# A change to a kernel

A Trainium2 kernel in Tile. Each change is traced through the code before it is run; then its result is given, and at the end why.

## The inputs

From the reference program:

~~~python
D_MODEL = 1024
BATCH = 1
SEQ = 512
DEPTH = 2
N_EVEN = (DEPTH + 1) // 2
N_ODD = DEPTH // 2
ATTN_HEADS = 4
QK_DIM = 64
V_DIM = 2 * QK_DIM
ATTN_WIDTH = ATTN_HEADS * V_DIM
Q_BLOCK = 128
LRU_WIDTH = D_MODEL // 2
LRU_HEADS = 4
LRU_HEAD_DIM = LRU_WIDTH // LRU_HEADS
CONV_WIDTH = 4
LRU_C = 8.0
LRU_MIN_RAD = 0.9
LRU_MAX_RAD = 0.999
Q_COLS = ATTN_HEADS * 2 * QK_DIM
K_COLS = ATTN_HEADS * 2 * QK_DIM
V_COLS = ATTN_WIDTH
IN_COLS = Q_COLS + K_COLS + V_COLS + 2 * LRU_WIDTH
MIX_WIDTH = ATTN_WIDTH + LRU_WIDTH
FOURIER_GROUPS = 4
FOURIER_GROUP_DIM = D_MODEL // FOURIER_GROUPS
D_FF = -(-8 * D_MODEL // (3 * 256)) * 256
EPS = 1e-6
kernel_name = 'hybrid_diffattn_rglru_fnet_encoder'
_drawn_inputs = setup_inputs
def setup_inputs(seed: int = 0) -> dict:
    key = jax.random.key(seed)
    ks = jax.random.split(key, 24)
    f32 = jnp.float32
    D = D_MODEL
    nrm = lambda k, shape, s: jax.random.normal(k, shape, f32) * s
    gain = lambda k, shape: 1.0 + 0.05 * jax.random.normal(k, shape, f32)
    rad2 = jax.random.uniform(ks[20], (N_EVEN, 2, LRU_WIDTH), f32,
                              LRU_MIN_RAD ** 2, LRU_MAX_RAD ** 2)
    a0 = jnp.sqrt(rad2)
    return {
        'x': jax.random.normal(ks[0], (BATCH, SEQ, D), f32),
        'ln_mix_pre': gain(ks[1], (DEPTH, D)),
        'ln_mix_post': gain(ks[2], (DEPTH, D)),
        'ln_ffn_pre': gain(ks[3], (DEPTH, D)),
        'ln_ffn_post': gain(ks[4], (DEPTH, D)),
        'w_in': nrm(ks[5], (N_EVEN, D, IN_COLS), D ** -0.5),
        'w_mix_out': nrm(ks[6], (N_EVEN, MIX_WIDTH, D), MIX_WIDTH ** -0.5),
        'lambda_q1': nrm(ks[7], (N_EVEN, QK_DIM), 0.1),
        'lambda_k1': nrm(ks[8], (N_EVEN, QK_DIM), 0.1),
        'lambda_q2': nrm(ks[9], (N_EVEN, QK_DIM), 0.1),
        'lambda_k2': nrm(ks[10], (N_EVEN, QK_DIM), 0.1),
        'attn_subln': gain(ks[11], (N_EVEN, V_DIM)),
        'conv_w': nrm(ks[12], (N_EVEN, CONV_WIDTH, LRU_WIDTH), CONV_WIDTH ** -0.5),
        'conv_b': nrm(ks[13], (N_EVEN, LRU_WIDTH), 0.01),
        'lru_w_a': nrm(ks[14], (N_EVEN, 2, LRU_HEADS, LRU_HEAD_DIM, LRU_HEAD_DIM), LRU_HEAD_DIM ** -0.5),
        'lru_b_a': nrm(ks[15], (N_EVEN, 2, LRU_WIDTH), 0.01),
        'lru_w_i': nrm(ks[16], (N_EVEN, 2, LRU_HEADS, LRU_HEAD_DIM, LRU_HEAD_DIM), LRU_HEAD_DIM ** -0.5),
        'lru_b_i': nrm(ks[17], (N_EVEN, 2, LRU_WIDTH), 0.01),
        'lru_lambda': jnp.log(a0) - jnp.log1p(-a0),
        'w_fourier_out': nrm(ks[18], (N_ODD, D, D), D ** -0.5),
        'w_ffn_gate': nrm(ks[19], (DEPTH, D, D_FF), D ** -0.5),
        'w_ffn_up': nrm(ks[21], (DEPTH, D, D_FF), D ** -0.5),
        'w_ffn_down': nrm(ks[22], (DEPTH, D_FF, D), D_FF ** -0.5),
    }
def setup_inputs(seed=0):
    import zlib
    import numpy as np
    out = dict(_drawn_inputs(seed))
    spreads = {}
    factors = {'lambda_q2': 5.371,
     'lambda_k2': 26.618,
     'lru_b_a': 51.938,
     'lru_b_i': 31.575,
     'lambda_q1': 64.0,
     'lambda_k1': 64.0}
    for name, (base, spread) in spreads.items():
        noise = np.random.default_rng([zlib.crc32(name.encode()), seed]).standard_normal(out[name].shape)
        drawn = base * np.exp(spread * noise) if base else spread * noise
        out[name] = __import__('jax').numpy.asarray(drawn.astype(out[name].dtype))
    for name, factor in factors.items():
        out[name] = (out[name] * factor).astype(out[name].dtype)
    return out
~~~

## The kernel

This version passes the check below.

~~~python
import math
from contextlib import ExitStack
import numpy as np
import concourse.bass as bass
import concourse.tile as tile
from concourse import mybir
from concourse._compat import with_exitstack
from concourse.masks import make_identity
F32 = mybir.dt.float32
F32R = mybir.dt.float32r
AF = mybir.ActivationFunctionType
ALU = mybir.AluOpType
AX = mybir.AxisListType
P = 128
D = 1024
S = 512
NT = S // P
KD = D // P
DFF = 2816
NF = DFF // P
HEADS = 4
QK = 64
EPS = 1e-6
LAM_INIT = 0.2
LRU_C = 8.0
NTILE = 33
NRAW = 3
LO_POOL = ()
HI_DVE = (4,5,6)
@with_exitstack
def encoder_kernel(
    ctx: ExitStack,
    tc: tile.TileContext,
    x, ln_mix_pre, ln_mix_post, ln_ffn_pre, ln_ffn_post, w_in, w_mix_out,
    lambda_q1, lambda_k1, lambda_q2, lambda_k2, attn_subln, conv_w, conv_b,
    lru_w_a, lru_b_a, lru_w_i, lru_b_i, lru_lambda, w_fourier_out,
    w_ffn_gate, w_ffn_up, w_ffn_down, alibi, dft_pos, dft_ch,
    out,
):
    nc = tc.nc
    V, A, G, T = nc.vector, nc.scalar, nc.gpsimd, nc.tensor
    const = ctx.enter_context(tc.tile_pool(name="const", bufs=1))
    xpool = ctx.enter_context(tc.tile_pool(name="xpool", bufs=1))
    hpool = ctx.enter_context(tc.tile_pool(name="hpool", bufs=1))
    gpool = ctx.enter_context(tc.tile_pool(name="gpool", bufs=2))
    raws = ctx.enter_context(tc.tile_pool(name="raws", bufs=NRAW))
    tiles = ctx.enter_context(tc.tile_pool(name="tiles", bufs=NTILE))
    small = ctx.enter_context(tc.tile_pool(name="small", bufs=8))
    dram = ctx.enter_context(tc.tile_pool(name="dram", bufs=1, space=bass.MemoryType.DRAM))
    psum = ctx.enter_context(tc.tile_pool(name="psum", bufs=8, space=bass.MemoryType.PSUM))
    uid = [0]
    def nm(s):
        uid[0] += 1
        return f"{s}_{uid[0]}"
    def tile1k(name, dtype=F32):
        return tiles.tile([P, 1024], dtype, name=nm(name), tag="t")
    def pair(name, dtype=F32):
        t_ = tile1k(name, dtype)
        return t_[:, 0:S], t_[:, S:2 * S]
    def bank(name):
        return psum.tile([P, S], F32, name=nm(name), tag="ps")
    def sm(name, n=1):
        return small.tile([P, n], F32, name=nm(name), tag=f"sm{n}")
    def f(ap):
        return ap.bitcast(F32)
    def order_after(ins, others):
        for b in others:
            tc.add_manual_dep(
                ins.ins, b.ins.name,
                mybir.DependencyInfo(mybir.DependencyClass.NoSync, mybir.DependencyReason.DATA),
                reason="order",
            )
    sets = {"name": None, "prev": [], "cur": []}
    def act(out_, in_, func, name, **kw):
        ins = A.activation(out_, in_, func, **kw)
        if sets["name"] != name:
            sets.update(name=name, prev=sets["cur"], cur=[])
        order_after(ins, sets["prev"])
        sets["cur"].append(ins)
        return ins
    def split(hi, lo, src, hi_eng=A, lo_eng=V):
        c = A.copy(hi, src) if hi_eng is A else hi_eng.tensor_copy(hi, src)
        lo_eng.tensor_tensor(out=lo, in0=src, in1=f(hi), op=ALU.subtract)
        return c
    def mm3(ps, l, r, start, stop, **kw):
        T.matmul(ps, lhsT=l[0], rhs=r[0], start=start, stop=False, **kw)
        T.matmul(ps, lhsT=l[0], rhs=r[1], start=False, stop=False, **kw)
        T.matmul(ps, lhsT=l[1], rhs=r[0], start=False, stop=stop, **kw)
    def gbc(ap, l, name, eng=G, after=None):
        g = gpool.tile([P, D], F32, name=nm(name), tag="g")
        d = eng.dma_start(g, ap[l:l + 1, :].broadcast_to([P, D]))
        if after is not None:
            order_after(d, [after])
        return g
    xt = [xpool.tile([P, D], F32, name=f"x{t}", tag=f"x{t}") for t in range(NT)]
    def load_x(t, n=1):
        for i in range(n):
            sl = slice(i * D // n, (i + 1) * D // n)
            nc.sync.dma_start(xt[t][:, sl], x[t * P:(t + 1) * P, sl])
    load_x(0, 2)
    grow = tile1k("grow")[0:1, :]
    nc.scalar.dma_start(grow, ln_mix_pre[0:1, :])
    units = []
    def unit_cols(ap, c0):
        return ("c", ap[:, c0:c0 + 256].rearrange("(kt p) f -> p kt f", p=P))
    def unit_rows(ap, r0):
        return ("r", ap[r0:r0 + 256, :].rearrange("(kt p) f -> p kt f", p=P))
    for u in (4, 5, 6, 7, "lru", 0, 2, 1, 3, 8, 9):
        if u == "lru":
            units.append(("l", None))
        else:
            units.append(unit_cols(w_in, u * 256))
    for u in (0, 2, 3, 1):
        units.append(unit_rows(w_mix_out, u * 256))
    def ffn_units(l):
        for u in range(NF // 2):
            units.append(unit_cols(w_ffn_gate[l], u * 256))
            units.append(unit_cols(w_ffn_up[l], u * 256))
        for u in range(NF // 2):
            units.append(unit_rows(w_ffn_down[l], u * 256))
    ffn_units(0)
    wfold = dram.tile([D, D], F32, name="wfold")
    wlast = dram.tile([P, D], F32, name="wlast")
    for u in range(4):
        units.append(unit_rows(wfold, u * 256))
    ffn_units(1)
    prepped = {}
    emitted = [0]
    consumed = [0]
    def prep_half(after=()):
        i = emitted[0]
        if i >= len(units):
            return
        kind, ap = units[i]
        halves = prepped.setdefault(i, [])
        h = len(halves)
        raw = raws.tile([P, 1024], F32, name=nm("raw"), tag="raw")
        if kind == "c":
            nc.sync.dma_start(raw.rearrange("p (k c) -> p k c", c=256), ap[:, 4 * h:4 * h + 4, :])
        elif kind == "r":
            nc.sync.dma_start(raw, ap[:, h, :])
        else:
            nc.sync.dma_start(raw.rearrange("p (dh j) -> p dh j", j=P),
                              (lru_w_a, lru_w_i)[h].rearrange("d h i j -> i (d h) j"))
        hi, lo = tile1k("whi", F32R), tile1k("wlo", F32R)
        order_after(split(hi, lo, raw, hi_eng=V if i in HI_DVE else A, lo_eng=G if i in LO_POOL else V), after)
        halves.append((hi, lo))
        if h:
            emitted[0] += 1
    rowx = {}
    def row_index(name, base, first):
        ix = const.tile([P, 1], mybir.dt.int32, name="ix" + name)
        G.iota(ix, pattern=[[0, 1]], base=base, channel_multiplier=-1)
        G.memset(ix[0:1, :], first)
        rowx[name] = bass.IndirectOffsetOnAxis(ap=ix, axis=0)
    def gather(tile_, rows_, ix):
        G.indirect_dma_start(out=tile_, out_offset=None, in_=rows_, in_offset=ix)
    def fold_w(g):
        a, b, c = (tile1k("fold") for _ in range(3))
        nc.sync.dma_start(a, w_fourier_out[g * 256:g * 256 + P, :])
        gather(b, w_fourier_out, rowx["w%d" % g])
        G.memset(b[0:1, :], 0.0)
        V.tensor_tensor(out=c, in0=a, in1=b, op=ALU.add)
        V.tensor_tensor(out=a, in0=a, in1=b, op=ALU.subtract)
        for z, w in enumerate((c, a)):
            G.dma_start(wfold[g * 256 + z * P:g * 256 + (z + 1) * P, :], w)
    def fold_last():
        a, b = tile1k("fold"), tile1k("fold", F32R)
        G.memset(a, 0.0)
        for q in range(3):
            nc.sync.dma_start(a[32 * q:32 * q + 4, :], w_fourier_out.rearrange("(g j) d -> g j d", j=256)[:, P, :])
        A.copy(b, a)
        V.tensor_tensor(out=b[32:64, :], in0=a[32:64, :], in1=f(b[32:64, :]), op=ALU.subtract)
        G.dma_start(wlast, f(b))
    def prep_one(after=()):
        prep_half(after)
        prep_half(after)
    last_unit = [len(units)]
    def next_unit(ahead=3):
        i = consumed[0]
        consumed[0] += 1
        while emitted[0] <= i + ahead and emitted[0] < last_unit[0]:
            prep_one()
        return prepped.pop(i)
    def wcol(unit, kt, c0, n):
        hi, lo = unit[kt // 4]
        o = (kt % 4) * 256 + c0
        return hi[:, o:o + n], lo[:, o:o + n]
    ident = const.tile([P, P], F32, name="ident")
    make_identity(nc, ident)
    junk = const.tile([P, S], F32, name="junk")
    for g in range(4):
        row_index("w%d" % g, g * 256 + 256, g * 256)
    row_index("c", 256, 0)
    row_index("d", P, P)
    row_index("oc", S, 256)
    row_index("od", 384, 384)
    mhalf = const.tile([P, 4], F32, name="mhalf")
    V.memset(mhalf, -0.5)
    RD = 1.0 / math.sqrt(D)
    def inv_rms(ssa, ssb):
        m0, m, r = sm("m"), sm("m"), sm("r")
        V.tensor_scalar(out=m0, in0=ssa, scalar1=EPS, scalar2=None, op0=ALU.add)
        V.tensor_tensor(out=m, in0=ssb, in1=m0, op=ALU.add)
        G.tensor_tensor(out=r, in0=m, in1=mhalf[:, 0:1], op=ALU.pow)
        return r
    def pre_stats(t, junk, after=None):
        ss = [sm("ss"), sm("ss")]
        for h in range(2):
            a = A.activation(junk[h], xt[t][:, h * S:(h + 1) * S], AF.Square, scale=RD, accum_out=ss[h])
            if after is not None:
                order_after(a, [after])
        return inv_rms(ss[0], ss[1])
    hn = {}
    def new_hn():
        hn["hi"] = hpool.tile([P, KD, S], F32R, name=nm("hnhi"), tag="hnhi")
        hn["lo"] = hpool.tile([P, KD, S], F32R, name=nm("hnlo"), tag="hnlo")
    def hns(kt, c0=0, n=S):
        return hn["hi"][:, kt, c0:c0 + n], hn["lo"][:, kt, c0:c0 + n]
    xn = {}
    def pre_norm(t, g, after=None):
        xs_ = pair("xn")
        r = pre_stats(t, xs_, after)
        for h in range(2):
            sl = slice(h * S, (h + 1) * S)
            V.scalar_tensor_tensor(out=xs_[h], in0=xt[t][:, sl], scalar=r, in1=g[h] if isinstance(g, list) else g[:, sl], op0=ALU.mult, op1=ALU.mult)
        xn[t] = xs_
    def turn_x(t):
        for h, xh in enumerate(xn.pop(t)):
            pt = bank("pT")
            for k in range(4):
                T.transpose(pt[:, k * P:(k + 1) * P], xh[:, k * P:(k + 1) * P], ident)
            dst = slice(t * P, (t + 1) * P)
            pv = pt.rearrange("p (k c) -> p k c", c=P)
            split(hn["hi"][:, h * 4:h * 4 + 4, dst], hn["lo"][:, h * 4:h * 4 + 4, dst], pv)
    def post_norm_a(ps, g):
        ys = pair("y")
        ss = [sm("ss"), sm("ss")]
        for h in range(2):
            V.tensor_tensor(out=ys[h], in0=ps[h], in1=g[:, h * S:(h + 1) * S], op=ALU.mult)
            sq[0] = A.activation(junk, ps[h], AF.Square, scale=RD, accum_out=ss[h])
        return ys, ss
    sq = [None]
    def post_norm_b(t, ys, ss):
        r = inv_rms(*ss)
        for h in range(2):
            sl = slice(h * S, (h + 1) * S)
            V.scalar_tensor_tensor(out=xt[t][:, sl], in0=ys[h], scalar=r, in1=xt[t][:, sl], op0=ALU.mult, op1=ALU.add)
    def post_norm(t, ps, g):
        post_norm_b(t, *post_norm_a(ps, g))
    def proj_tok(ks, lhs, chunk, tail, finish, late=None, hook=None, spare=False):
        ps = [[bank("pj"), bank("pj")] for _ in range(NT)]
        nk = len(ks)
        ws = {}
        ls = {}
        def part(t, h, i):
            if i not in ls:
                ls[i] = lhs(ks[i])
            if i not in ws:
                if not spare:
                    ls[i + 1] = lhs(ks[i + 1])
                ws[i], ws[i + 1] = next_unit(3 if i + 2 < nk else 2)
            mm3(ps[t][h], [a[:, t * P:(t + 1) * P] for a in ls[i]],
                [b[:, h * S:(h + 1) * S] for b in ws[i]], i == 0, i == nk - 1)
        def chunks(ts):
            for i0 in range(0, nk - tail, chunk):
                for t in ts:
                    for i in range(i0, i0 + chunk):
                        for h in range(2):
                            part(t, h, i)
                        if hook:
                            hook()
        chunks(range(NT - spare))
        for t in range(NT):
            seq = [(h, i) for h in range(2) for i in range(nk - tail, nk)]
            if spare and t == 0:
                seq.sort(key=lambda hi: hi[1] == nk - 1)
            for n, (h, i) in enumerate(seq):
                part(t, h, i)
                if hook:
                    hook()
                if late and t >= 2 and n == tail - 1:
                    late(t - 2)
            finish(t, ps[t])
            if spare and t == 0:
                chunks([NT - 1])
        if late:
            deferred.extend((lambda: late(2), lambda: late(3)))
    deferred = []
    def col_tiles(unit_list, consume, halves, late=False):
        if halves:
            pss = [bank("pc") for _ in unit_list]
            for h in range(2):
                for (u, c), ps in zip(unit_list, pss):
                    for kt in range(KD):
                        mm3(ps[:, h * 256:(h + 1) * 256], wcol(u, kt, c, P), hns(kt, h * 256, 256), kt == 0, kt == KD - 1)
                    if deferred and (h == 1 or c == P) and not (late and h == 0):
                        deferred.pop(0)()
                while late and deferred:
                    deferred.pop(0)()
            for i, ps in enumerate(pss):
                consume(i, ps)
        else:
            for i, (u, c) in enumerate(unit_list):
                ps = bank("pc")
                for kt in range(KD):
                    mm3(ps, wcol(u, kt, c, P), hns(kt), kt == 0, kt == KD - 1)
                consume(i, ps)
    vs = []
    def v_part(t, j):
        if j == 0:
            vs.append(bank("pv"))
        ps = vs[t][:, j * 256:(j + 1) * 256]
        for kt in range(KD):
            mm3(ps, hns(kt, t * P, P), wcol(uv[j], kt, 0, 256), kt == 0, kt == KD - 1)
        if j:
            hl = pair("v", F32R)
            split(*hl, vs[t])
            vs[t] = hl
    zeros = tile1k("zeros", F32R)[:, 0:S]
    V.memset(f(zeros), 0.0)
    ones = const.tile([1, P], F32R, name="ones")
    V.memset(f(ones), 1.0)
    pz = bank("pz")
    for n in range(10):
        T.matmul(pz, lhsT=zeros[:, 0:P], rhs=zeros, start=True, stop=True)
    new_hn()
    grows = [tile1k("grow", F32R)[0:1, :] for n in range(2)]
    split(*grows, grow)
    g_pre0 = [bank("pg"), bank("pg")]
    for h in range(2):
        for n in range(2):
            T.matmul(g_pre0[h], lhsT=ones, rhs=grows[n][:, h * S:(h + 1) * S], start=n == 0, stop=n == 1)
    pre_norm(0, g_pre0)
    prep_half()
    load_x(1)
    turn_x(0)
    prep_half()
    load_x(2)
    pre_norm(1, g_pre0)
    load_x(3)
    uv = [next_unit(-1)]
    v_part(0, 0)
    turn_x(1)
    pre_norm(2, g_pre0)
    prep_half()
    v_part(1, 0)
    turn_x(2)
    pre_norm(3, g_pre0)
    prep_half()
    uv.append(next_unit(-1))
    v_part(2, 0)
    turn_x(3)
    v_part(0, 1)
    v_part(3, 0)
    prep_one()
    v_part(1, 1)
    vecs = {}
    row0 = 0
    vrows = const.tile([P, P], F32, name="vrows")
    V.memset(vrows, 0.0)
    for name, ap in (
        ("cw", conv_w[0].rearrange("k (c p) -> (k c) p", p=P)),
        ("cb", conv_b[0].rearrange("(c p) -> c p", p=P)),
        ("ba", lru_b_a[0].rearrange("d (c p) -> (d c) p", p=P)),
        ("bi", lru_b_i[0].rearrange("d (c p) -> (d c) p", p=P)),
        ("lamv", lru_lambda[0].rearrange("d (c p) -> (d c) p", p=P)),
        ("subg", attn_subln[0].rearrange("(c p) -> c p", p=P)),
    ):
        n = ap.shape[0]
        nc.sync.dma_start(vrows[row0:row0 + n, :], ap)
        vecs[name] = (row0, n)
        row0 += n
    lv = const.tile([P, 4, QK], F32, name="lv")
    for n, ap in enumerate((lambda_q1, lambda_k1, lambda_q2, lambda_k2)):
        nc.sync.dma_start(lv[:, n, :], ap[0:1, :].broadcast_to([P, QK]))
    uxr = [next_unit(1), next_unit(0)]
    xc, xcs = [None] * 4, [None] * 4
    vcols = const.tile([P, P], F32, name="vcols")
    cw, cb, ba, bi, lamv, subg = (vcols[:, r:r + n] for r, n in vecs.values())
    def turn_vecs():
        pvec = bank("pvec")
        T.transpose(pvec[:, 0:P], vrows, ident)
        V.tensor_copy(vcols, pvec[:, 0:P])
    xcp = [None] * 2
    def take_xr(c, ps):
        if c % 2 == 0:
            xcp[c // 2] = pair("xc")
        y = xcp[c // 2][c % 2]
        A.activation(y, ps, AF.Identity, bias=cb[:, c:c + 1], scale=cw[:, 8 + c:9 + c])
        for k, (o, i_) in ((0, (slice(2, S), slice(0, S - 2))), (1, (slice(1, S), slice(0, S - 1))), (3, (slice(0, S - 1), slice(1, S)))):
            V.scalar_tensor_tensor(out=y[:, o], in0=ps[:, i_], scalar=cw[:, k * 4 + c:k * 4 + c + 1], in1=y[:, o], op0=ALU.mult, op1=ALU.add)
        xc[c], xcs[c] = y, pair("xcs", F32R)
        split(*xcs[c], y)
    def make_xr(c):
        ps = bank("pxr")
        for kt in range(KD):
            mm3(ps, wcol(uxr[c // 2], kt, (c % 2) * P, P), hns(kt), kt == 0, kt == KD - 1)
        take_xr(c, ps)
    turn_vecs()
    make_xr(0)
    prep_one()
    make_xr(1)
    prep_one()
    lam2 = const.tile([P, 2], F32, name="lam2")
    lj = const.tile([P, QK], F32, name="lj")
    for m in range(2):
        V.tensor_tensor(out=lj, in0=lv[:, 2 * m, :], in1=lv[:, 2 * m + 1, :], op=ALU.mult)
        V.reduce_sum(out=lam2[:, m:m + 1], in_=lj, axis=AX.X)
    elam = const.tile([P, 2], F32, name="elam")
    act(elam, lam2, AF.Exp, "exp")
    nlam = const.tile([P, 1], F32, name="nlam")
    V.scalar_tensor_tensor(out=nlam, in0=elam[:, 0:1], scalar=LAM_INIT, in1=elam[:, 1:2], op0=ALU.add, op1=ALU.subtract)
    V.tensor_scalar(out=nlam, in0=nlam, scalar1=-1.0, scalar2=None, op0=ALU.mult)
    subg2 = const.tile([P, 1], F32, name="subg2")
    V.tensor_scalar(out=subg2, in0=subg, scalar1=1.0 - LAM_INIT, scalar2=None, op0=ALU.mult)
    n8 = [const.tile([P, 8], F32, name=f"n8_{i}") for i in range(6)]
    V.tensor_scalar(out=n8[0], in0=lamv, scalar1=-1.0, scalar2=None, op0=ALU.mult)
    V.tensor_tensor(out=n8[1], in0=lamv, in1=n8[0], op=ALU.max)
    act(n8[2], n8[1], AF.Exp, "exp", scale=-1.0)
    V.tensor_scalar(out=n8[3], in0=n8[2], scalar1=2.0, scalar2=None, op0=ALU.add)
    V.reciprocal(n8[3], n8[3])
    V.tensor_tensor(out=n8[3], in0=n8[2], in1=n8[3], op=ALU.mult)
    V.tensor_tensor(out=n8[4], in0=n8[3], in1=n8[3], op=ALU.mult)
    V.memset(n8[5], 2.0 / 19.0)
    for k in (17, 15, 13, 11, 9, 7, 5, 3, 1):
        V.tensor_tensor(out=n8[5], in0=n8[5], in1=n8[4], op=ALU.mult)
        V.tensor_scalar(out=n8[5], in0=n8[5], scalar1=2.0 / k, scalar2=None, op0=ALU.add)
    V.tensor_tensor(out=n8[5], in0=n8[5], in1=n8[3], op=ALU.mult)
    V.tensor_scalar(out=n8[0], in0=n8[0], scalar1=0.0, scalar2=None, op0=ALU.max)
    V.tensor_tensor(out=n8[5], in0=n8[5], in1=n8[0], op=ALU.add)
    cl = const.tile([P, 8], F32, name="cl")
    clh = const.tile([P, 8], F32, name="clh")
    V.tensor_scalar(out=cl, in0=n8[5], scalar1=-LRU_C, scalar2=None, op0=ALU.mult)
    V.tensor_scalar(out=clh, in0=cl, scalar1=0.5, scalar2=None, op0=ALU.mult)
    ulru = next_unit(0)
    gates = {}
    last_ix = [None]
    def make_gates(c):
        for d in range(2):
            g2 = pair("gate")
            for n, b_ in enumerate((ba, bi)):
                ps = bank("pg")
                o = (d * 4 + c) * P
                mm3(ps, [w[:, o:o + P] for w in ulru[n]], xcs[c], True, True)
                act(g2[n], ps, AF.Sigmoid, "sigmoid", bias=b_[:, d * 4 + c:d * 4 + c + 1])
            last_ix[0] = G.tensor_tensor(out=g2[1], in0=g2[1], in1=xc[c], op=ALU.mult)
            gates[d, c] = g2
    lru_ac = {}
    thp = {}
    def lru_decay(d, c):
        r, ix = gates[d, c]
        if d == 0:
            thp[c] = pair("th")
        j = d * 4 + c
        th = thp[c][d]
        act(th, r, AF.Tanh, "exp", scale=clh[:, j:j + 1])
        act(r, r, AF.Exp, "exp", scale=cl[:, j:j + 1])
        V.scalar_tensor_tensor(out=th, in0=r, scalar=1.0, in1=th, op0=ALU.add, op1=ALU.mult)
        V.tensor_scalar(out=r, in0=th, scalar1=1.0, scalar2=None, op0=ALU.add)
        V.scalar_tensor_tensor(out=th, in0=th, scalar=2.0, in1=th, op0=ALU.add, op1=ALU.mult)
        lru_ac[d, c] = (r, th, ix)
    hsum = [None] * 4
    def lru_root(d, c):
        a_, q, ix = lru_ac[d, c]
        act(q, q, AF.Sqrt, "sqrt", scale=-1.0)
        G.tensor_tensor(out=ix, in0=ix, in1=q, op=ALU.mult)
    def lru_scan(d, c):
        a_, q, u = lru_ac.pop((d, c))
        if d == 0:
            sc = V.tensor_tensor_scan(out=u, data0=a_, data1=u, initial=0.0, op0=ALU.mult, op1=ALU.add)
            hsum[c] = u
        else:
            sc = V.tensor_tensor_scan(out=u[:, ::-1], data0=a_[:, ::-1], data1=u[:, ::-1], initial=0.0, op0=ALU.mult, op1=ALU.add)
        order_after(sc, [last_score[0]])
        if d:
            G.tensor_tensor(out=hsum[c], in0=hsum[c], in1=u, op=ALU.add)
    qks = {}
    bias = {}
    halves = (slice(0, QK), slice(QK, 2 * QK))
    def proj_qk(h0):
        qh = {}
        for z in range(2):
            u = next_unit(1)
            for h in (h0, h0 + 1):
                if z == 0:
                    bias[h] = tile1k("bias")
                    G.dma_start(bias[h][:, 0:896], alibi[h])
                ps = bank("pqk")
                for kt in range(KD):
                    mm3(ps, wcol(u, kt, (h - h0) * P, P), hns(kt), kt == 0, kt == KD - 1)
                    if kt == KD // 2 - 1:
                        yield
                a = pair("qk", F32R)
                split(*a, ps)
                if z == 0:
                    qh[h] = a
                else:
                    qks[h] = (qh[h], a)
                yield
    probs = {}
    sums = {}
    last_score = [None]
    def scores(h, t):
        q_, k_ = qks[h]
        pr = pair("p")
        if t == 0:
            sums[h] = sm("sums", 8)
        s_ = sums[h]
        ps = [bank("psc"), bank("psc")]
        for n, (i, j) in enumerate(((0, 0), (0, 1), (1, 0))):
            for m, sl in enumerate(halves):
                T.matmul(ps[m], lhsT=q_[i][sl, t * P:(t + 1) * P], rhs=k_[j][sl, :], start=n == 0, stop=n == 2)
        for m in range(2):
            mn = sm("mn")
            last_score[0] = V.tensor_tensor_reduce(out=pr[m], in0=ps[m], in1=bias[h][:, 384 - t * P:384 - t * P + S],
                                   op0=ALU.add, op1=ALU.min, scale=-1.0 / math.sqrt(QK), scalar=3.0e38, accum_out=mn)
            act(pr[m], pr[m], AF.Exp, "exp", scale=-1.0, bias=mn, accum_out=s_[:, m * NT + t:m * NT + t + 1])
        c1 = sm("c1")
        V.reciprocal(c1, s_[:, NT + t:NT + t + 1])
        V.scalar_tensor_tensor(out=c1, in0=c1, scalar=nlam, in1=s_[:, t:t + 1], op0=ALU.mult, op1=ALU.mult)
        V.scalar_tensor_tensor(out=pr[0], in0=pr[1], scalar=c1, in1=pr[0], op0=ALU.mult, op1=ALU.add)
        probs[h, t] = pr[0]
    aT = {}
    def turn(h, t):
        a_ = probs.pop((h, t))
        if t % 2 == 0:
            aT[h] = [tile1k("aT", F32R).rearrange("p (k q) -> p k q", q=2 * P) for _ in range(2)]
        pT = bank("paT")
        for kt in range(4):
            T.transpose(pT[:, kt * P:(kt + 1) * P], a_[:, kt * P:(kt + 1) * P], ident)
        split(*[a[:, :, (t % 2) * P:(t % 2 + 1) * P] for a in aT[h]], pT.rearrange("p (k q) -> p k q", q=P))
    poT, oT, pos_, on = {}, {}, {}, {}
    def av(h, j):
        if j == 0:
            poT[h] = bank("poT")
        for kt in range(4):
            mm3(poT[h][:, j * 256:(j + 1) * 256], [b[:, h * P:(h + 1) * P] for b in vs[kt]], [a[:, kt, :] for a in aT[h]], kt == 0, kt == 3)
        if j == 1:
            oT[h] = pair("oT")
            A.copy(oT[h][0], poT[h])
    def norm_o(h):
        po = bank("po")
        for t in range(NT):
            T.transpose(po[:, t * P:(t + 1) * P], oT[h][0][:, t * P:(t + 1) * P], ident)
        o = oT[h][1]
        A.activation(o, po, AF.Square)
        m = sm("m4", 4)
        V.reduce_sum(out=m, in_=o.rearrange("p (t d) -> p t d", d=P), axis=AX.X)
        s2 = sm("s2", 4)
        V.scalar_tensor_tensor(out=s2, in0=sums[h][:, 0:NT], scalar=P * EPS, in1=sums[h][:, 0:NT], op0=ALU.mult, op1=ALU.mult)
        V.tensor_tensor(out=m, in0=m, in1=s2, op=ALU.add)
        V.tensor_scalar(out=m, in0=m, scalar1=1.0 / P, scalar2=None, op0=ALU.mult)
        r = sm("r4", 4)
        G.tensor_tensor(out=r, in0=m, in1=mhalf, op=ALU.pow)
        for t in range(NT):
            A.activation(o[:, t * P:(t + 1) * P], po[:, t * P:(t + 1) * P], AF.Copy, scale=r[:, t:t + 1])
        on[h] = o
    mixT = [None] * 8
    def turn_o(h):
        pT = bank("pmT")
        for t in range(NT):
            T.transpose(pT[:, t * P:(t + 1) * P], on[h][:, t * P:(t + 1) * P], ident)
        hi, lo = mixT[h] = pair("mx", F32R)
        A.activation(hi, pT, AF.Copy, scale=subg2)
        V.scalar_tensor_tensor(out=lo, in0=pT, scalar=subg2, in1=f(hi), op0=ALU.mult, op1=ALU.subtract)
    yg = [None] * 4
    ygp = [None] * 2
    def proj_yg():
        for c in range(4):
            if c % 2 == 0:
                u = next_unit(1)
                ygp[c // 2] = pair("yg")
            ps = bank("pyg")
            for kt in range(KD):
                mm3(ps, wcol(u, kt, (c % 2) * P, P), hns(kt), kt == 0, kt == KD - 1)
                if kt == KD // 2 - 1:
                    yield
            if c < 3:
                A.copy(ygp[c // 2][c % 2], ps)
                ps = ygp[c // 2][c % 2]
            yg[c] = ps
            yield
    def take_yg(c):
        y = ygp[c // 2][c % 2]
        act(y, yg[c], AF.Gelu_apprx_tanh, "gelu")
        V.tensor_tensor(out=y, in0=y, in1=hsum[c], op=ALU.mult)
        mixT[4 + c] = pair("mx", F32R)
        split(*mixT[4 + c], y)
    fill = proj_qk(0)
    make_xr(2)
    make_gates(0)
    make_xr(3)
    make_gates(1)
    v_part(2, 1)
    prep_one()
    make_gates(2)
    make_gates(3)
    lru = [(d, c) for c in range(4) for d in range(2)]
    for dc in lru:
        lru_decay(*dc)
    v_part(3, 1)
    for _ in fill:
        pass
    for dc in lru:
        lru_root(*dc)
    steps = [(h, t) for h in range(HEADS) for t in range(NT)]
    n = len(steps)
    def finish_step(i):
        def step(lag):
            return steps[i - lag] if 0 <= i - lag < n else (None, None)
        h, t = step(3)
        if h is not None and t % 2:
            av(h, t // 2)
        h, t = step(2)
        if h is not None:
            turn(h, t)
        h, t = step(4)
        if t == NT - 1:
            norm_o(h)
        h, t = step(6)
        if t == NT - 1:
            turn_o(h)
    scans = list(lru)
    for i in range(n):
        scores(*steps[i])
        if i % 8 == 0:
            fill = proj_qk(2) if i == 0 else proj_yg()
        next(fill)
        if i % 3 and scans:
            lru_scan(*scans.pop(0))
        finish_step(i)
        if i in (12,15):
            prep_one()
    last = HEADS - 1
    rest = {
        0: lambda: (av(last, 0), turn(last, NT - 2)),
        1: lambda: turn(last, NT - 1),
        3: lambda: turn_o(last - 1),
        4: lambda: av(last, 1),
        5: lambda: norm_o(last),
        15: lambda: turn_o(last),
        2: lambda: (take_yg(0), take_yg(1)),
        6: lambda: (take_yg(2), take_yg(3)),
    }
    count = [0]
    def drain():
        if count[0] in rest:
            rest[count[0]]()
        count[0] += 1
    def ffn(l, after, tail, hook=None, wide=False, early=None):
        gated = [None] * NF
        def consume(i, ps, u):
            fc = 2 * u + (i % 2)
            if i < 2:
                if i == 0:
                    gated[fc], gated[fc + 1] = pair("gated")
                act(gated[fc], ps, AF.Silu, "silu")
            else:
                V.tensor_tensor(out=gated[fc], in0=gated[fc], in1=ps, op=ALU.mult)
        if wide:
            ug, uu, vg = next_unit(2), next_unit(1), next_unit(0)
            col_tiles([(ug, 0), (ug, P), (uu, 0), (uu, P), (vg, 0), (vg, P)],
                      lambda i, ps: consume(i, ps, 0) if i < 4 else consume(i - 4, ps, 1), True, True)
            vu = next_unit(3)
            col_tiles([(vu, 0), (vu, P)], lambda i, ps: consume(i + 2, ps, 1), False)
        for u in range(2 if wide else 0, NF // 2):
            if early:
                early(u)
            ug = next_unit(3 if u else 1)
            uu = next_unit(3 if u else 0)
            col_tiles([(ug, 0), (ug, P), (uu, 0), (uu, P)], lambda i, ps, u=u: consume(i, ps, u), u == 0)
        g = gbc(ln_ffn_post, l, "gpost")
        def lhs(k):
            hl = pair("gs", F32R)
            split(*hl, gated[k])
            return hl
        def finish(t, ps):
            post_norm(t, ps, g)
            after(t)
        proj_tok(range(NF), lhs, 2, tail, finish, hook=hook)
    g_post0 = gbc(ln_mix_post, 0, "gpost", after=last_ix[0])
    g_fpre0 = gbc(ln_ffn_pre, 0, "gpre", after=last_ix[0])
    new_hn()
    def fin0(t, ps):
        post_norm(t, ps, g_post0)
        pre_norm(t, g_fpre0)
    proj_tok((0, 1, 4, 5, 6, 7, 2, 3), lambda k: mixT[k], 2, 6, fin0, turn_x, drain, True)
    hf = [None] * NT
    def pre_norm_tok(t):
        r = pre_stats(t, [junk, junk])
        h = tile1k("h")
        V.tensor_tensor(out=h, in0=xt[t], in1=g_pre1[0], op=ALU.mult)
        hv = h.rearrange("p (g c) -> p g c", c=256)
        w = tile1k("w")
        wv = w.rearrange("p (z g c) -> p z g c", g=4, c=P)
        V.tensor_copy(wv[:, :, :, 0:1].rearrange("p z g c -> p g (z c)"), hv[:, :, 0:256:P])
        V.tensor_tensor(out=wv[:, 0, :, 1:P], in0=hv[:, :, 1:P], in1=hv[:, :, 255:P:-1], op=ALU.add)
        V.tensor_tensor(out=wv[:, 1, :, 1:P], in0=hv[:, :, 1:P], in1=hv[:, :, 255:P:-1], op=ALU.subtract)
        hi = hn["hi"][:, 2 * t:2 * t + 2, :].rearrange("p a b -> p (a b)")
        lo = hn["lo"][:, 2 * t:2 * t + 2, :].rearrange("p a b -> p (a b)")
        for z in range(2):
            sl = slice(z * S, (z + 1) * S)
            A.activation(hi[:, sl], w[:, sl], AF.Copy, scale=r)
            V.scalar_tensor_tensor(out=lo[:, sl], in0=w[:, sl], scalar=r, in1=f(hi[:, sl]), op0=ALU.mult, op1=ALU.subtract)
        hf[t] = (hi, lo)
    g_pre1 = []
    scratch = dram.tile([2 * P, D], F32, name="scratch")
    def after0(t):
        if t == 0:
            new_hn()
        pre_norm_tok(t)
        if t >= 2:
            nc.sync.dma_start(scratch[(t - 2) * P:(t - 1) * P, :], xt[t])
    chT = []
    def chw(i):
        return chT[i // 8][:, (i % 8) * P:(i % 8 + 1) * P]
    def load_ch():
        chT.extend(tile1k("ch", F32R) for _ in range(2))
        for z in range(2):
            for n in range(2):
                G.dma_start(chw(2 * z + n), dft_ch[n, :, z * 256:z * 256 + P])
        G.memset(f(chT[0][:, S:]), 0.0)
        G.memset(f(chT[1]), 0.0)
        for g in range(4):
            G.dma_start(chw(4 + g)[g:g + 1, :], dft_ch[0, 0:1, 512:512 + P])
            for q in range(3):
                G.dma_start(chw(8 + g)[:, 32 * q + g:32 * q + g + 1], dft_ch[0, :, P:P + 1])
            G.dma_start(chw(12)[g:g + 1, g:g + 65:32], dft_ch[0, 0:1, 0:3])
    posT = []
    calls = [0]
    def load_dft():
        calls[0] += 1
        if calls[0] == 8:
            load_ch()
        if calls[0] == 24:
            g_pre1.append(gbc(ln_mix_pre, 1, "gpre"))
        k = len(posT)
        if k < 4 and calls[0] >= 32 + 4 * k:
            posT.append([])
            for z in range(2):
                w = tile1k("pos", F32R)
                G.dma_start(w[:, 0:257], dft_pos[z, k * P:(k + 1) * P, 0:257])
                G.dma_start(w[:, 258:513], dft_pos[z, k * P:(k + 1) * P, 257:512])
                G.memset(f(w[:, 257:258]), 0.0)
                q = sm("q", 2)
                ends = f(w[:, 0:257:256])
                G.tensor_scalar(out=q, in0=ends, scalar1=0.5, scalar2=None, op0=ALU.mult)
                G.tensor_tensor(out=w[:, 0:1], in0=q[:, 0:1], in1=q[:, 1:2], op=ALU.add)
                G.tensor_tensor(out=w[:, 256:257], in0=q[:, 1:2], in1=q[:, 0:1], op=ALU.subtract)
                posT[k].append(w)
    last_unit[0] = len(units) - 4 - NF // 2 * 3
    ffn(0, after0, 6, load_dft, early=lambda u: fold_w(u - 1) if 0 < u < 5 else fold_last() if u == 5 else None)
    last_unit[0] = len(units)
    prep_one()
    xr = [xt[1], xpool.tile([P, D], F32, name=nm("x2"), tag="x2"), xpool.tile([P, D], F32, name=nm("x3"), tag="x3"), xt[0]]
    ups = {}
    def pos_dft(g, ts):
        if g not in ups:
            ups[g] = bank("put")
        ps = ups[g]
        for t in ts:
            for z, (r0, o0, n) in enumerate(((0, 0, 258), (257, 256, 256))):
                o = (z * 4 + g) * P
                mm3(ps[:, o0:o0 + n], [a[:, o:o + P] for a in hf[t]], [a[:, r0:r0 + n] for a in posT[t]],
                    t == 0 and z == 0, t == 3 and z == 1, skip_group_check=True)
    def pos_rest(ts):
        if "r" not in ups:
            ups["r"] = bank("put")
        ps = ups["r"]
        for t in ts:
            mm3(ps[0:4, 0:258], [a[:, S:2 * S:P] for a in hf[t]],
                [a[:, 0:258] for a in posT[t]], t == 0, t == 3)
    uts = {}
    def take_u(g):
        uts[g] = pair("u", F32R)
        split(*uts[g], ups[g])
    for g in range(4):
        pos_dft(g, (0, 1, 2))
    pos_rest((0, 1, 2))
    pos_rest((3,))
    uts["r"] = pair("u", F32R)
    split(*[a[0:4, 0:258] for a in uts["r"]], ups["r"][0:4, 0:258])
    for g in range(4):
        pos_dft(g, (3,))
        take_u(g)
    prep_one()
    feo = hpool.tile([P, 16, 256], F32R, name=nm("feo"), tag="hnhi")
    rows_ = hpool.tile([P, 4, D], F32R, name=nm("rows"), tag="hnlo")
    wr, fr = rows_[:, 0, :], rows_[:, 1, 0:258]
    ends = rows_[:, 2, 0:4], rows_[:, 2, 4:8]
    G.dma_start(f(wr), wlast)
    fe, fo = [None] * 4, [None] * 4
    def ch_dft(g):
        pe, po = bank("pe"), bank("po")
        ut, ur = uts[g], uts["r"]
        mm3(pe[:, 0:258], (chw(0), chw(1)), [a[:, 0:258] for a in ut], True, False)
        for a in ur:
            T.matmul(pe[:, 0:258], lhsT=chw(4 + g)[0:4, :], rhs=a[0:4, 0:258], start=False, stop=a is ur[1])
        mm3(po[:, 0:256], (chw(2), chw(3)), [a[:, 256:512] for a in ut], True, True)
        eo = feo[:, 4 * g:4 * g + 4, :]
        e, o = fe[g], fo[g] = (eo[:, 0, :], eo[:, 1, :]), (eo[:, 2, :], eo[:, 3, :])
        split(*e, pe[:, 0:256])
        split(*[a[:, g:g + 1] for a in ends], pe[:, 256:257])
        for a in o:
            G.memset(f(a[:, 0:1]), 0.0)
        split(*[a[:, 1:256] for a in o], po[:, 1:256])
    def ch_rest():
        ps = bank("pe")
        n = 0
        for g in (0, 1, 2, 3, "r"):
            for a in uts[g]:
                k = 4 if g == "r" else P
                T.matmul(ps[:, 0:258], lhsT=chw(12 if g == "r" else 8 + g)[0:k, :], rhs=a[0:k, 0:258], start=n == 0, stop=n == 9)
                n += 1
        A.copy(fr, ps[:, 0:258])
        V.tensor_tensor(out=fr[64:P, :], in0=ps[64:P, 0:258], in1=f(fr[64:P, :]), op=ALU.subtract)
    for g in range(4):
        ch_dft(g)
    ch_rest()
    gather(xr[1], scratch, rowx["d"])
    gather(xr[2], scratch, rowx["c"])
    g_post1 = gbc(ln_mix_post, 1, "gpost")
    g_fpre1 = gbc(ln_ffn_pre, 1, "gpre")
    xt[:] = xr
    prep_one()
    prep_one()
    wf = [next_unit(-1) for g in range(4)]
    prep_one()
    psm = [[[bank("pm"), bank("pm")] for _ in range(2)] for _ in range(2)]
    def map_part(i, h, g):
        sl = slice(i * P, (i + 1) * P)
        d = slice(h * S, (h + 1) * S)
        ps = psm[i]
        mm3(ps[0][h], [a[:, sl] for a in fe[g]], [a[:, d] for a in wf[g][0]], g == 0, False)
        mm3(ps[1][h], [a[:, sl] for a in fo[g]], [a[:, d] for a in wf[g][1]], g == 0, g == 3)
    def map_rest(i, h):
        sl = slice(i * P, (i + 1) * P)
        d = slice(h * S, (h + 1) * S)
        T.matmul(psm[i][0][h], lhsT=fr[:, sl], rhs=wr[:, d], start=False, stop=True)
    def map_row(h):
        d = slice(h * S, (h + 1) * S)
        row = psm[0][1][h][0:1, :]
        T.matmul(row, lhsT=fr[:, 256:257], rhs=wr[:, d], start=False, stop=False)
        for g in range(4):
            mm3(row, [a[:, g:g + 1] for a in ends], [a[:, d] for a in wf[g][0]], False, False)
    def map_out(i):
        ts, ys = pair("yt"), pair("y")
        for h in range(2):
            copied[0] = A.copy(ts[h], psm[i][1][h])
        halves = []
        for z in (0, 1) if i else (1, 0):
            for h in range(2):
                V.tensor_tensor(out=ys[h], in0=psm[i][0][h], in1=ts[h], op=ALU.add if z else ALU.subtract)
            halves.append(((3 - z, z)[i], *post_norm_a(ys, g_post1)))
            ys = ts
        if i:
            prep_one(copied)
        for t, yg, ss in halves:
            post_norm_b(t, yg, ss)
        for t, yg, ss in halves:
            pre_norm(t, g_fpre1, after=sq[0])
    copied = [None]
    for i in (1, 0):
        for g in range(4):
            for h in range(2):
                if g == 3 and i == 0:
                    map_row(h)
                map_part(i, h, g)
        for h in range(2):
            map_rest(i, h)
        if i == 0:
            new_hn()
            turn_x(0)
            turn_x(1)
        map_out(i)
    deferred.extend((lambda: turn_x(2), lambda: turn_x(3)))
    def after1(t):
        if t in (1, 2):
            G.indirect_dma_start(out=out, out_offset=rowx[("od", "oc")[t - 1]], in_=xt[t], in_offset=None)
            return
        r = (P, None, None, 0)[t]
        for h, q in enumerate((nc.sync, A)):
            q.dma_start(out[r:r + P, h * S:(h + 1) * S], xt[t][:, h * S:(h + 1) * S])
    ffn(1, after1, 4, wide=True)
_INS = ['x', 'ln_mix_pre', 'ln_mix_post', 'ln_ffn_pre', 'ln_ffn_post', 'w_in', 'w_mix_out',
        'lambda_q1', 'lambda_k1', 'lambda_q2', 'lambda_k2', 'attn_subln', 'conv_w', 'conv_b',
        'lru_w_a', 'lru_b_a', 'lru_w_i', 'lru_b_i', 'lru_lambda', 'w_fourier_out',
        'w_ffn_gate', 'w_ffn_up', 'w_ffn_down']
_SQUEEZE = {'x', 'w_in', 'w_mix_out', 'lru_w_a', 'lru_w_i', 'w_fourier_out'}
def _parts(a):
    def r12(v):
        m, e = np.frexp(v)
        return np.ldexp(np.rint(m * 4096.0) / 4096.0, e)
    hi = r12(a)
    lo = r12(a - hi)
    return np.stack([hi, lo]).astype(np.float32)
def _constants():
    p = np.arange(P)[:, None]
    u = np.arange(896)[None, :]
    slopes = 2.0 ** (-8.0 * np.arange(1, HEADS + 1) / HEADS)
    alibi = (-math.sqrt(QK) * slopes[:, None, None] * np.abs(p - (u - 384))).astype(np.float32)
    s = np.arange(S)
    ang = 2.0 * np.pi * ((s[:, None] * s[None, :]) % S) / S
    pos = np.empty((S, S))
    pos[:, :256] = np.cos(ang[:, :256])
    pos[:, 256] = np.cos(ang[:, 256])
    pos[:, 257:] = np.sin(ang[:, 1:256])
    pos /= math.sqrt(S)
    c = np.arange(256)
    angc = 2.0 * np.pi * ((c[:, None] * c[None, :]) % 256) / 256
    chm = np.stack([np.cos(angc), np.sin(angc)]) / 16.0
    chm = chm.reshape(2, 2, P, 256).transpose(2, 1, 0, 3).reshape(P, 1024)
    return {'alibi': alibi, 'dft_pos': _parts(pos), 'dft_ch': _parts(chm)}
def kernel(**inputs):
    import concourse.bacc as _bacc
    import concourse.tile as _tile
    from concourse.bass_utils import run_bass_kernel_spmd as _run
    nc = _bacc.Bacc("TRN2", target_bir_lowering=False, num_devices=1)
    arrays, args = {}, []
    given = {}
    for name in _INS:
        a = np.ascontiguousarray(inputs[name])
        if name in _SQUEEZE:
            a = a.reshape(a.shape[1:])
        given[name] = a
    given.update(_constants())
    for name, a in given.items():
        arrays[f"in_{name}_dram"] = a
        args.append(nc.dram_tensor(f"in_{name}_dram", a.shape, mybir.dt.from_np(a.dtype), kind="ExternalInput").ap())
    args.append(nc.dram_tensor("out_0_dram", (S, D), F32, kind="ExternalOutput").ap())
    with _tile.TileContext(nc) as tc:
        encoder_kernel(tc, *args)
    r = _run(nc, [arrays], core_ids=[0])
    return r.results[0]["out_0_dram"].reshape(1, S, D)
~~~

## The check

Each version is built for the chip and then run in the instruction-level simulator with its race detector on. The run must end, and the outputs must be finite and agree with the reference within bounds. A version can fail by a data race, a semaphore race, a deadlock, NaN or inf, wrong values, a read of memory that it has not written, or a refusal by the build. The simulator fills memory that was never written with NaN and refuses most reads of bytes that still belong to an earlier tile. Tile gives a tile its slot at its first write; tiles of one tag take their slots in the order in which the code first writes them, while other ready work may be reordered; a deadlock over slots is found when the kernel is built.

## Change 1, to the kernel above

~~~diff
--- before.py
+++ after.py
@@ -259,7 +259,7 @@
             if i not in ws:
                 if not spare:
                     ls[i + 1] = lhs(ks[i + 1])
-                ws[i], ws[i + 1] = next_unit(3 if i + 2 < nk else 2)
+                ws[i], ws[i + 1] = next_unit((3 if i else 1) if spare else 3 if i + 2 < nk else 2)
             mm3(ps[t][h], [a[:, t * P:(t + 1) * P] for a in ls[i]],
                 [b[:, h * S:(h + 1) * S] for b in ws[i]], i == 0, i == nk - 1)
         def chunks(ts):
@@ -639,6 +639,8 @@
         3: lambda: turn_o(last - 1),
         4: lambda: av(last, 1),
         5: lambda: norm_o(last),
+        7: prep_one,
+        8: prep_one,
         15: lambda: turn_o(last),
         2: lambda: (take_yg(0), take_yg(1)),
         6: lambda: (take_yg(2), take_yg(3)),
~~~

### Trace

1. Hunks.
- Hunk 1 changes the look-ahead that `part` gives `next_unit`. With `spare` it is 1 for i = 0 and 3 otherwise, where it was 3, 3, 3, 2. Without `spare` it is unchanged. It affects when weight units take tag "t" (33 slots, four tiles per unit) and raw slots.
- Hunk 2 adds `prep_one` at drain counts 7 and 8. Same tags; no new operand or name.

2. Unit numbers. `units` has w_in and lru at 0..10, w_mix_out at 11..14, and ffn 0 gate/up pairs from 15. Emission up to `proj_tok`:
- The early `prep_half`/`prep_one` calls emit 0, 1, 2; `uxr` emits 3; two `prep_one` emit 4, 5; the one after `v_part(2, 1)` emits 6.
- `proj_qk(0)` reaches 7. `proj_qk(2)` reaches 8 at i = 0 and 9 at i = 4. `proj_yg` reaches 10 at i = 8 and 11 at i = 12.
- `if i in (12,15)` adds 12 and 13.
So `emitted[0]` is 14 and `consumed[0]` is 11 on entry.

3. Does the lower look-ahead starve a consumer? At i = 0 unit 11 is taken, and ahead 1 asks for 12, already emitted. At i = 2 unit 12 is taken with ahead 3: 14 and 15 are emitted. `prepped.pop(i)` always finds its two halves. Closed by `emitted[0] <= i + ahead`.

4. Where do counts 7 and 8 fall? `chunks(range(3))` has nk - tail = 2, so three t times two i gives hooks 0..5. For t = 0 the sorted `seq` is (0,2),(0,3),(0,4),(0,5),(0,6),(1,2)..(1,6),(0,7),(1,7). Count 6 follows (0,2), 7 follows (0,3), 8 follows (0,4), 15 follows (1,6). Count 7 emits unit 16. At (0,4) `next_unit(3)` takes 13 and wants 16, which is there. Count 8 emits unit 17. At (0,6) unit 14 is taken and wants 17, also there.
Before the change, emission here stopped at 16: (0,6) used ahead 2. Unit 17 is thus four additional tiles, first written before `turn_o(last)` and before `finish(0)`.

5. Does tag "t" have room for unit 17? Tiles held at count 8:
- units 11..16: 6 x 4 = 24;
- mixT 0, 1, 2 and 4..7: 7 (`take_yg` at counts 2 and 6, `turn_o(2)` at 3), total 31.
Unit 17 asks for four: 35 against `NTILE = 33`, leaving aside oT[3]. At best the first half fits, and the second half's `whi` needs a 34th slot.

6. Can any of the 31 be released without going past unit 17 in allocation order?
- Units 15 and 16 are read in `ffn(0)`, whose matmuls need all of `hn`, hence all four `finish` calls. No.
- Units 12..14 and mixT 2, 4..7 are read in the tail for t = 0..3. No sooner than t = 3.
- Unit 11 and mixT 0, 1 have last readers in `chunks([NT - 1])`, written after `finish(0)`. Could these matmuls be moved ahead, since they need no new "t" tile?

7. Test through PSUM, 8 banks of tag "ps". t = 0..2 hold six "pj" banks, closed only after i = 7, which reads mixT[3]. `turn_o(3)` first-writes its "pmT" bank ahead of the t = 3 banks, and that bank is freed only by `A.activation(hi, pT, ...)` and the `lo` subtract, which write `mixT[3] = pair("mx", F32R)`, a "t" tile after unit 17. So six plus one are held and only one of t = 3's two banks can start. `part(3, 1, 0)` needs either pmT's bank or one from t = 0, and both need mixT[3]. Every tile of unit 11 and of mixT 0, 1 is read for h = 1, so none is released.

8. The cycle: unit 17's second half waits for a "t" slot; every slot's holder waits for t = 3's second bank or later; that bank waits for mixT[3]; mixT[3] comes after unit 17 in the tag's first-write order. Freeing oT[3] gives nothing further, as step 5 did not count it.

9. Does the same count explain that the earlier version ran? There units 11..16 (24) and mixT (8) make 32 at `finish(0)`, and `y` is the 33rd; `xn` takes y's slot after `post_norm_b`. `chunks([NT - 1])` then releases unit 11 and mixT 0, 1 before `finish(1)`. That is exactly 33, with no spare slot, so the count agrees with the constant.

10. Remaining places. `ffn(0)` at u = 0 takes 15 and 16 with ahead 1 and 0, finding both; at u = 1 unit 17 would be ready. Raw buffers rotate without holding later work. No operand legality changes and no ordering of data is removed; values would be unaffected.

11. Forecast: the only fault found is the slot cycle, independent of timing, since it follows from first-write order and capacity. The build should report a deadlock over tag "t" at unit 17, before any simulation.

Verdict before the run: it deadlocks (chance of passing: 4 in 100).

### Result

The version deadlocked.

~~~text
DeadlockException: Deadlock detected!
Tile gpost_660_4004 (needed by I-4005, InstDMACopy from kernel.py::91) is waiting for a slot of tag 'g' of pool 'gpool' (bufs=2); all of that tag's slots are held by gpost_349_1912, gpre_350_1914.
Tile pj_360_1925 (needed by I-2174, InstMatmult from kernel.py::86) is waiting for a slot of tag 'ps' of pool 'psum' (bufs=8); all of that tag's slots are held by pj_353_1918, pj_354_1919, pj_355_1920, pj_356_1921, pj_357_1922, pj_358_1923, pj_359_1924, pmT_401_2129.
Tile whi_399_2104 (needed by I-2106, InstTensorCopy from kernel.py::82) is waiting for a slot of tag 't' of pool 'tiles' (bufs=33); all of that tag's slots are held by mx_264_1544, mx_320_1786, mx_366_1975, mx_367_1980, mx_369_1994, mx_387_2070, mx_388_2075, whi_295_1684, whi_298_1690, whi_307_1732, whi_310_1738, whi_344_1902, whi_347_1908, whi_376_2043, whi_379_2049, whi_382_2055, whi_385_2061, whi_390_2083, whi_393_2089, whi_396_2098, wlo_296_1685, wlo_299_1691, wlo_308_1733, wlo_311_1739, wlo_345_1903, wlo_348_1909, wlo_377_2044, wlo_380_2050, wlo_383_2056, wlo_386_2062, wlo_391_2084, wlo_3 [cut]
Tile raw_473_2657 (needed by I-2658, InstDMACopy from kernel.py::139) is waiting for a slot of tag 'raw' of pool 'raws' (bufs=3); all of that tag's slots are held by raw_398_2102, raw_467_2645, raw_470_2651.
If the tiles on a line above must be live at the same time, raise bufs= for their tag or give some of them another tag.
  line 934, in kernel: with _tile.TileContext(nc) as tc:
~~~

## Trying a fix

Step 5 found this fault, and steps 7 and 8 its cycle: `whi_399` is unit 17's second half, refused by tag "t" (`bufs=33`); `pj_360` is t = 3's second bank, kept out by seven `pj` and `pmT_401`. The repair here is to end emission at unit 16, as `3 if i else 1` does not.

~~~diff
--- before.py
+++ after.py
@@ -260,5 +260,5 @@
                 if not spare:
                     ls[i + 1] = lhs(ks[i + 1])
-                ws[i], ws[i + 1] = next_unit((3 if i else 1) if spare else 3 if i + 2 < nk else 2)
+                ws[i], ws[i + 1] = next_unit((2 if i else 1) if spare else 3 if i + 2 < nk else 2)
             mm3(ps[t][h], [a[:, t * P:(t + 1) * P] for a in ls[i]],
                 [b[:, h * S:(h + 1) * S] for b in ws[i]], i == 0, i == nk - 1)
~~~

Unit 12 now brings only 14, count 7 brings 15 and count 8 brings 16; taking 13 and 14 asks for nothing more. Units 11..16 and eight `mixT` tiles make 32, leaving `y` the 33rd slot, as in the passing version. No unit is written earlier than there. The risk is zero slack: units 14 to 16 come later than before, between other tiles, but the slot count at every one of those points is no higher. Chance of passing: 93 in 100.

The patched version passed the check.

The run confirms that the build finishes and the outputs agree once emission before `turn_o(last)` ends at unit 16; the patched version was not run on a chip. The patch is a cure that adds no ordering and keeps both `prep_one` entries. It gives up prefetching unit 17 there. By the code, look-ahead 2 at i = 6 with `8: prep_one` removed would also stop at 16 (not run).

## Why change 1 failed

The deciding rule is in the check's text: tiles of one tag are first written in code order, so `mixT[3]` cannot pass a unit that the code writes before it and that finds no slot. Before the change, look-ahead 2 at i = 6 and the absence of `prep_one` at counts 7 and 8 kept emission at 16, so `turn_o(last)` found a slot.

On a chip. The build stops while the instructions are being ordered, so no program exists and nothing reaches a chip.

The trace in hindsight. The trace's forecast was right. Steps 5 to 8 decided it, and the message confirms them. Its list of holders shows no `oT` between `mx` and `whi`, where its order would put it, so `oT[3]` was likely already free, as step 5 allowed. The patched version's pass agrees with step 9: emission ends at the same unit as in the kernel at the top, with 33 tiles for 33 slots.

Step 10 is false in "Raw buffers rotate without holding later work": the message has `raw_473` waiting while `raw_398`, `raw_467` and `raw_470` hold all three slots, a consequence of the cycle. The unit numbers of step 2 and the hook counts of step 4 recount correctly. Step 6 overstates that the matmuls of `ffn(0)` on units 15 and 16 "need all of `hn`": at u = 0 `col_tiles` runs in halves, and its h = 0 matmuls read only the columns of t = 0 and 1. Its answer stands, because the h = 1 matmuls read the same weight tiles and need t = 2 and 3. The trace named no second fault.

To carry over. When a change adds the first write of a tile or moves one earlier in the code, count the live tiles of its tag at that write, and check whether every holder's release depends on that tile or on a tile of the same tag that is first written later, following that dependence through PSUM banks too.
